# Column-split layout for the first adaLN modulation rows: projection matmuls, PSUM copy-out and turn

A Trainium2 kernel in raw Bass, reviewed for correctness before it was run.

## The reference

~~~python
import jax, jax.numpy as jnp
from jax import lax
import numpy as np
D_MODEL = 2048
BATCH = 1
SEQ = 128
DEPTH = 2
DEC_BATCH = 1
DEC_SEQ = 256
PAST_LEN = 128
GRID_W = 64
HEAD_DIM = 64
ATTN_W = D_MODEL // 2
N_HEADS = ATTN_W // HEAD_DIM
N_KV_HEADS = 4
GQA_GROUP = N_HEADS // N_KV_HEADS
KV_W = N_KV_HEADS * HEAD_DIM
POOL_W = D_MODEL // 4
POOL_WINDOWS = (2, 4, 8, 16)
POOL_GROUPS = len(POOL_WINDOWS)
POOL_GW = POOL_W // POOL_GROUPS
CONV_W = D_MODEL // 4
CONV_K = 31
MIX_W = ATTN_W + POOL_W + CONV_W
IN_W = ATTN_W + 2 * KV_W + POOL_W + 2 * CONV_W
WINDOW = 128
BLOCK = 128
D_FF = 4 * D_MODEL
ROPE_BASE = 10000.0
EPS = 1e-6
NEG = -1e30
kernel_name = 'hybrid_pool_swa_conformer_flow_step'
def rms_norm(x, g):
    xf = x.astype(jnp.float32)
    y = xf * lax.rsqrt(jnp.mean(xf * xf, axis=-1, keepdims=True) + EPS)
    return (y * g.astype(jnp.float32)).astype(x.dtype)
def layer_norm(x, g, b):
    xf = x.astype(jnp.float32)
    mu = jnp.mean(xf, axis=-1, keepdims=True)
    var = jnp.mean(jnp.square(xf - mu), axis=-1, keepdims=True)
    y = (xf - mu) * lax.rsqrt(var + EPS)
    return (y * g.astype(jnp.float32) + b.astype(jnp.float32)).astype(x.dtype)
def rope_2d(x, rows):
    half = HEAD_DIM // 2
    quarter = half // 2
    inv_freq = 1.0 / (ROPE_BASE ** (jnp.arange(quarter, dtype=jnp.float32) / quarter))
    row_pos = jnp.repeat(jnp.arange(rows, dtype=jnp.float32), GRID_W)
    col_pos = jnp.tile(jnp.arange(GRID_W, dtype=jnp.float32), rows)
    def rotate(u, pos):
        ang = pos[:, None] * inv_freq[None, :]
        cos = jnp.cos(ang)[None, :, None, :]
        sin = jnp.sin(ang)[None, :, None, :]
        u1, u2 = u[..., :quarter], u[..., quarter:]
        return jnp.concatenate([u1 * cos - u2 * sin, u2 * cos + u1 * sin], axis=-1)
    xf = x.astype(jnp.float32)
    out = jnp.concatenate([rotate(xf[..., :half], row_pos), rotate(xf[..., half:], col_pos)], axis=-1)
    return out.astype(x.dtype)
def sink_softmax(s, sink_b):
    sk = jnp.broadcast_to(sink_b.astype(jnp.float32), s.shape[:-1] + (1,))
    return jax.nn.softmax(jnp.concatenate([s, sk], axis=-1), axis=-1)[..., :-1]
def ctx_attention(q, k, v, sink):
    B, S = q.shape[0], q.shape[1]
    qg = q.reshape(B, S, N_KV_HEADS, GQA_GROUP, HEAD_DIM)
    s = jnp.einsum('bqkgd,bpkd->bkgqp', qg, k).astype(jnp.float32) * (HEAD_DIM ** -0.5)
    p = sink_softmax(s, sink.reshape(1, N_KV_HEADS, GQA_GROUP, 1, 1))
    o = jnp.einsum('bkgqp,bpkd->bqkgd', p.astype(v.dtype), v)
    return o.reshape(B, S, ATTN_W)
def latent_attention(q, k, v, ck, cv, sink):
    B, T = q.shape[0], q.shape[1]
    nb = T // BLOCK
    qb = q.reshape(B, nb, BLOCK, N_KV_HEADS, GQA_GROUP, HEAD_DIM)
    pad = ((0, 0), (BLOCK, BLOCK), (0, 0), (0, 0))
    kp = jnp.pad(k, pad).reshape(B, nb + 2, BLOCK, N_KV_HEADS, HEAD_DIM)
    vp = jnp.pad(v, pad).reshape(B, nb + 2, BLOCK, N_KV_HEADS, HEAD_DIM)
    kw = jnp.concatenate([kp[:, :-2], kp[:, 1:-1], kp[:, 2:]], axis=2)
    vw = jnp.concatenate([vp[:, :-2], vp[:, 1:-1], vp[:, 2:]], axis=2)
    qi = jnp.arange(BLOCK)
    kj = jnp.arange(3 * BLOCK)
    bi = jnp.arange(nb)
    rel = kj[None, :] - BLOCK - qi[:, None]
    kpos = bi[:, None] * BLOCK - BLOCK + kj[None, :]
    valid = (jnp.abs(rel) <= WINDOW)[None] & ((kpos >= 0) & (kpos < T))[:, None, :]
    scale = HEAD_DIM ** -0.5
    s_loc = jnp.einsum('bnqkgd,bnskd->bnkgqs', qb, kw).astype(jnp.float32) * scale
    s_loc = jnp.where(valid[None, :, None, None], s_loc, NEG)
    s_ctx = jnp.einsum('bnqkgd,bpkd->bnkgqp', qb, ck).astype(jnp.float32) * scale
    n_loc = 3 * BLOCK
    p = sink_softmax(jnp.concatenate([s_loc, s_ctx], axis=-1),
                     sink.reshape(1, 1, N_KV_HEADS, GQA_GROUP, 1, 1)).astype(v.dtype)
    o = (jnp.einsum('bnkgqs,bnskd->bnqkgd', p[..., :n_loc], vw)
         + jnp.einsum('bnkgqp,bpkd->bnqkgd', p[..., n_loc:], cv))
    return o.reshape(B, T, ATTN_W)
def pool_mixer(u, w_pool, pool_scale):
    B, S = u.shape[0], u.shape[1]
    uf = u.astype(jnp.float32).reshape(B, S, POOL_GROUPS, POOL_GW)
    cs = jnp.concatenate([jnp.zeros((B, 1, POOL_GROUPS, POOL_GW), jnp.float32),
                          lax.cumsum(uf, axis=1)], axis=1)
    t = jnp.arange(S)
    halfw = jnp.array([w // 2 for w in POOL_WINDOWS])
    wins = jnp.array(POOL_WINDOWS)
    lo = jnp.clip(t[:, None] - halfw[None, :], 0, S)
    hi = jnp.clip(t[:, None] - halfw[None, :] + wins[None, :], 0, S)
    gidx = jnp.arange(POOL_GROUPS)[None, :]
    wsum = cs[:, hi, gidx] - cs[:, lo, gidx]
    mean = wsum / (hi - lo).astype(jnp.float32)[None, :, :, None]
    pooled = (mean - uf).astype(u.dtype)
    y = jnp.einsum('bsgc,gcd->bsgd', pooled, w_pool).reshape(B, S, POOL_W)
    return y * pool_scale
def conv_mixer(u, conv_dw, conv_b, ln_g, ln_b, w_pw):
    a, g = jnp.split(u, 2, axis=-1)
    h = a * jax.nn.sigmoid(g)
    h = lax.conv_general_dilated(h, conv_dw[:, None, :], window_strides=(1,),
                                 padding=[(CONV_K // 2, CONV_K // 2)],
                                 dimension_numbers=('NWC', 'WIO', 'NWC'),
                                 feature_group_count=CONV_W) + conv_b
    h = jax.nn.silu(layer_norm(h, ln_g, ln_b))
    return h @ w_pw
def trunk_layer(x, cvec, ctx_kv, lp):
    mods = jnp.split(jax.nn.silu(cvec) @ lp['w_ada'] + lp['b_ada'], 6, axis=-1)
    sh1, sc1, g1, sh2, sc2, g2 = [m[:, None, :] for m in mods]
    B, S = x.shape[0], x.shape[1]
    h = rms_norm(x, lp['g_pre1']) * (1.0 + sc1) + sh1
    z = h @ lp['w_in']
    o1 = ATTN_W
    o2 = o1 + KV_W
    o3 = o2 + KV_W
    o4 = o3 + POOL_W
    q = z[..., :o1].reshape(B, S, N_HEADS, HEAD_DIM)
    k = z[..., o1:o2].reshape(B, S, N_KV_HEADS, HEAD_DIM)
    v = z[..., o2:o3].reshape(B, S, N_KV_HEADS, HEAD_DIM)
    pu = z[..., o3:o4]
    cu = z[..., o4:]
    if ctx_kv is None:
        attn = ctx_attention(q, k, v, lp['sink'])
        kv_out = (k, v)
    else:
        rows = S // GRID_W
        attn = latent_attention(rope_2d(q, rows), rope_2d(k, rows), v, ctx_kv[0], ctx_kv[1], lp['sink'])
        kv_out = None
    pool = pool_mixer(pu, lp['w_pool'], lp['pool_scale'])
    conv = conv_mixer(cu, lp['conv_dw'], lp['conv_b'], lp['conv_ln_g'], lp['conv_ln_b'], lp['w_conv_pw'])
    mix = jnp.concatenate([attn, pool, conv], axis=-1) @ lp['w_out']
    x = x + g1 * rms_norm(mix, lp['g_post1'])
    h = rms_norm(x, lp['g_pre2']) * (1.0 + sc2) + sh2
    f = jnp.square(jax.nn.relu(h @ lp['w_mlp1'])) @ lp['w_mlp2']
    x = x + g2 * rms_norm(f, lp['g_post2'])
    return x, kv_out
def setup_inputs(seed: int = 0) -> dict:
    key = jax.random.key(seed)
    ks = jax.random.split(key, 24)
    def nrm(k, shape, scale):
        return jax.random.normal(k, shape, jnp.float32) * scale
    return {
        'x_prompt': nrm(ks[0], (BATCH, SEQ, D_MODEL), 1.0),
        'x_sample': nrm(ks[1], (DEC_BATCH, DEC_SEQ, D_MODEL), 1.0),
        'cache_k': nrm(ks[2], (DEC_BATCH, DEPTH, PAST_LEN, N_KV_HEADS, HEAD_DIM), 1.0),
        'cache_v': nrm(ks[3], (DEC_BATCH, DEPTH, PAST_LEN, N_KV_HEADS, HEAD_DIM), 1.0),
        'c': nrm(ks[4], (DEC_BATCH, D_MODEL), 1.0),
        'c_ctx': nrm(ks[5], (D_MODEL,), 1.0),
        'w_ada': nrm(ks[6], (DEPTH, D_MODEL, 6 * D_MODEL), D_MODEL ** -0.5),
        'b_ada': nrm(ks[7], (DEPTH, 6 * D_MODEL), 0.02),
        'g_pre1': 1.0 + nrm(ks[8], (DEPTH, D_MODEL), 0.02),
        'g_post1': 1.0 + nrm(ks[9], (DEPTH, D_MODEL), 0.02),
        'g_pre2': 1.0 + nrm(ks[10], (DEPTH, D_MODEL), 0.02),
        'g_post2': 1.0 + nrm(ks[11], (DEPTH, D_MODEL), 0.02),
        'w_in': nrm(ks[12], (DEPTH, D_MODEL, IN_W), D_MODEL ** -0.5),
        'sink': nrm(ks[13], (DEPTH, N_HEADS), 0.5),
        'w_pool': nrm(ks[14], (DEPTH, POOL_GROUPS, POOL_GW, POOL_GW), POOL_GW ** -0.5),
        'pool_scale': 1.0 + nrm(ks[15], (DEPTH, POOL_W), 0.1),
        'conv_dw': nrm(ks[16], (DEPTH, CONV_K, CONV_W), CONV_K ** -0.5),
        'conv_b': nrm(ks[17], (DEPTH, CONV_W), 0.02),
        'conv_ln_g': 1.0 + nrm(ks[18], (DEPTH, CONV_W), 0.02),
        'conv_ln_b': nrm(ks[19], (DEPTH, CONV_W), 0.02),
        'w_conv_pw': nrm(ks[20], (DEPTH, CONV_W, CONV_W), CONV_W ** -0.5),
        'w_out': nrm(ks[21], (DEPTH, MIX_W, D_MODEL), MIX_W ** -0.5),
        'w_mlp1': nrm(ks[22], (DEPTH, D_MODEL, D_FF), D_MODEL ** -0.5),
        'w_mlp2': nrm(ks[23], (DEPTH, D_FF, D_MODEL), D_FF ** -0.5),
    }
def reference(x_prompt, x_sample, cache_k, cache_v, c, c_ctx, w_ada, b_ada, g_pre1, g_post1,
              g_pre2, g_post2, w_in, sink, w_pool, pool_scale, conv_dw, conv_b, conv_ln_g,
              conv_ln_b, w_conv_pw, w_out, w_mlp1, w_mlp2):
    xp = x_prompt
    xs = x_sample
    cvec_ctx = c_ctx[None, :]
    new_ks = []
    new_vs = []
    for l in range(DEPTH):
        lp = {
            'w_ada': w_ada[l], 'b_ada': b_ada[l],
            'g_pre1': g_pre1[l], 'g_post1': g_post1[l], 'g_pre2': g_pre2[l], 'g_post2': g_post2[l],
            'w_in': w_in[l], 'sink': sink[l], 'w_pool': w_pool[l], 'pool_scale': pool_scale[l],
            'conv_dw': conv_dw[l], 'conv_b': conv_b[l], 'conv_ln_g': conv_ln_g[l],
            'conv_ln_b': conv_ln_b[l], 'w_conv_pw': w_conv_pw[l], 'w_out': w_out[l],
            'w_mlp1': w_mlp1[l], 'w_mlp2': w_mlp2[l],
        }
        xp, (k_l, v_l) = trunk_layer(xp, cvec_ctx, None, lp)
        new_ks.append(k_l)
        new_vs.append(v_l)
        xs, _ = trunk_layer(xs, c, (cache_k[:, l], cache_v[:, l]), lp)
    new_k = jnp.stack(new_ks, axis=1)
    new_v = jnp.stack(new_vs, axis=1)
    return (xp, xs, new_k, new_v)
_drawn_inputs = setup_inputs
def setup_inputs(seed=0):
    import zlib
    import numpy as np
    out = dict(_drawn_inputs(seed))
    spreads = {}
    factors = {'g_pre1': 2.946,
     'g_post1': 4.326,
     'g_pre2': 4.622,
     'g_post2': 4.843,
     'sink': 64.0,
     'conv_b': 7.116,
     'conv_ln_g': 8.0,
     'conv_ln_b': 8.0,
     'cache_k': 8.0,
     'cache_v': 8.0}
    for name, (base, spread) in spreads.items():
        noise = np.random.default_rng([zlib.crc32(name.encode()), seed]).standard_normal(out[name].shape)
        drawn = base * np.exp(spread * noise) if base else spread * noise
        out[name] = __import__('jax').numpy.asarray(drawn.astype(out[name].dtype))
    for name, factor in factors.items():
        out[name] = (out[name] * factor).astype(out[name].dtype)
    return out
~~~

## The kernel before

This version passed the check below.

Parts that the change does not touch are left out, as marked.

~~~python
from contextlib import ExitStack
import concourse.bass as bass
from concourse import mybir
F32 = mybir.dt.float32
F32R = mybir.dt.float32r
ALU = mybir.AluOpType
ACT = mybir.ActivationFunctionType
AX_X = mybir.AxisListType.X
P = 128
D = 2048
DEPTH = 2
CTX, LAT = 128, 256
TOK = CTX + LAT
GROUPS = ((0, 0, CTX), (1, CTX, TOK))
DT = D // P
HD = 64
HEADS, KV_HEADS = 16, 4
D_FF = 4 * D
TAPS = 31
CONV_UNITS = 26
POOL_WINDOWS = (2, 4, 8, 16)
EPS = 1e-6
SCALE = HD ** -0.5
Q0, K0, V0, PU0, CA0, CG0 = 0, 8, 10, 12, 16, 20
SLOTS = 4
UC = 256
CHUNK = 8
CHUNKS = D_FF // P // CHUNK
NC = 512
TT = TOK // P
Q_IN, Q_OUT, Q_MLP = 0, 12, 20
Q_CHUNK = 8
Q_LAYER = Q_MLP + CHUNKS * Q_CHUNK
B_IN, B_MLP = 0, 12
B_CHUNK = 4
B_LAYER = B_MLP + CHUNKS * B_CHUNK
ADA_BLOCKS = 5 * D // UC
ADA_WIDE = 6 * D // NC
MODS_END = (ADA_BLOCKS, ADA_BLOCKS + ADA_WIDE)
SH1, SC1, G1, SH2, SC2, G2 = (DT * i for i in range(6))
ADA_CU, ADA_QKV, ADA_MIX = 16, 18, 26
PARTS = ((0, 4), (4, 7))
WIDE_QUADS = ((1, 2), (3, 4), (6, 7))
WIDE_TURNS = (2, 5, 7)
WIDE_BLOCKS = ({0: ((0, 20, 1), (1, 0, 2), (1, 1, 2)), 4: ((1, 8, 3), (1, 9, 3), (1, 10, 3))},
# ... lines 46 to 52 left out
C_HALF = TAPS // 2
CONV_BLOCK = P + 2 * C_HALF
CONV_PAD = TT * CONV_BLOCK
P_HALF = max(POOL_WINDOWS) // 2
POOL_PAD = P_HALF + CTX + 2 * P_HALF + LAT + P_HALF
POOL_LAT = P_HALF + CTX + 2 * P_HALF
BANK_SUM, BANK_VAR = 4, 5
BANK_ACC, BANK_ADA = 4, 7
ADA_FIRST = (7, 6)
X_BANKS = (4, 5)
PAIRS = 8
ADA_FIRST_BLOCKS = 8
ADA_ASIDE = ADA_FIRST_BLOCKS - 2
MOD = 256
TURN_BANKS = (0, 1, 4, 5)
G_PRE1, G_POST1, G_PRE2, G_POST2 = 0, 16, 32, 48
POOL_S, CONV_B, LN_G, LN_B = 64, 68, 72, 76
ROWS_A = 80
STEPS = [(pair, what) for pair in range(HEADS // 2) for what in range(3)]
LAST = len(STEPS)
AHEAD = 4
ADA_STEPS = 3 * (ADA_BLOCKS - ADA_MIX) // 2
# ... lines 75 to 92 left out
def backbone(nc, x_prompt, x_sample, cache_k, cache_v, c, c_ctx, w_ada, b_ada, g_pre1, g_post1, g_pre2,
# ... lines 94 to 96 left out
    with ctx:
        def sem(name):
            return ctx.enter_context(nc.semaphore(name))
        base = -(-nc.sbuf_base // 32) * 32
        arena_bytes = nc.sbuf_bytes_remaining // 32 * 32 - 32
        ctx.enter_context(nc.sbuf_tensor("arena", [P, arena_bytes // 4], F32))
# ... lines 103 to 121 left out
        hid_lo = at("hid_lo", [CHUNK, TOK], F32R, t_at + 4 * CHUNK * TOK)
        raw = new("raw", [SLOTS, 4, UC])
        w_hi = new("w_hi", [SLOTS, 4, UC], F32R)
        w_lo = new("w_lo", [SLOTS, 4, UC], F32R)
        ada_raw = new("ada_raw", [SLOTS, 4, UC])
        ident = new("ident", [P])
        ones = new("ones", [P])
        fold = new("fold", [32])
        sel = fold[:, 0:2]
        cond = new("cond", [DT, 32])
        folded = cond[:, :, 2:4].rearrange("p n g -> p g n")
        mods = new("mods", [DEPTH, 6 * DT, 2])
        sums_at = top[0]
        ada_sums = new("ada_sums", [2, NC])
        rstd = at("rstd", [TOK], F32, sums_at)
        ada_s = at("ada_s", [UC], F32, sums_at + 4 * TOK)
        masks = at("masks", [2, P], F32, sums_at + 4 * (TOK + UC))
        o_sb = at("o_sb", [2, P], F32, sums_at)
        pa = new("pa", [DEPTH, ROWS_A])
# ... lines 141 to 176 left out
        junk = at("junk", [2, NC], F32, z_at + 4 * 16 * TOK)
        ada_aside = at("ada_aside", [SLOTS, 4, UC], F32, z_at)
        ada_row = at("ada_row", [NC], F32, z_at + 4 * 20 * TOK)
        stats_at = z_at + 4 * (19 * TOK + 256)
        ss_f = at("ss_f", [TT, 4], F32, stats_at)
# ... lines 182 to 191 left out
        ps = ctx.enter_context(nc.psum_tensor("ps", [P, 8, 512], F32))
# ... lines 193 to 204 left out
        x0_squared, x0_var, x0_std, x0_ready = sems("x0_squared x0_var x0_std x0_ready")
        ada_used, ada_copied, ada_turned, mods_ready, sums_flipped, sums_folded = sems(
            "ada_used ada_copied ada_turned mods_ready sums_flipped sums_folded")
        rows_landed, sinks_landed, consts_ready = sems("rows_landed sinks_landed consts_ready")
        prompt_landed, sample_landed = sems("prompt_landed sample_landed")
# ... lines 210 to 230 left out
        def per_token(t, n, lo=0, hi=TOK):
            return t[:, lo:hi].unsqueeze(1).to_broadcast([P, n, hi - lo])
        def wide(w, j):
            return w[:, j % 4, :, :].rearrange("p a b -> p (a b)").rearrange("p (k n) -> p k n", k=2)
        def tokens(t):
            return slice(P * t, P * t + P)
        block = ctx.enter_context(nc.Block())
        @block.sync
        def _(sp):
# ... lines 240 to 243 left out
            def load_wide(j, q, w, layer, row, col, wait=True):
                if wait:
                    sp.wait_ge(lo_ready, 4 * q + j - 3)
                src = w[layer, bass.ds(row, 2 * P), bass.ds(col, NC)].rearrange("(k p) n -> p k n", p=P)
                sp.dma_start(wide(raw, j), src).then_inc(raw_landed[j % 4], 16)
            def load_ada(layer, m, j):
                sp.wait_ge(ada_used, 4 * m + j - 3)
                src = w_ada[layer, 512 * j:512 * j + 512, bass.ds(m * UC, UC)]
                sp.dma_start(ada_raw[:, j, :, :], src.rearrange("(k p) n -> p k n", p=P)).then_inc(ada_landed[j], 16)
            def load_ada_wide(layer, lo, i, b, j):
                sp.wait_ge(ada_used, wide_before(layer, lo, i, 0) * 8 + (4 * (ADA_BLOCKS + b) + j - 3))
                of, begin, step = WIDE_BLOCKS[layer][lo][b // 2]
                src = w_ada[of, 1024 * (b % 2) + 2 * P * j:1024 * (b % 2) + 2 * P * j + 2 * P, bass.ds(i * (step * NC) + begin * NC, NC)]
                sp.dma_start(wide(ada_raw, j), src.rearrange("(k p) n -> p k n", p=P)).then_inc(ada_landed[j], 16)
            def part(w, layer, row, col):
                return w[layer, bass.ds(row, 512), bass.ds(col, UC)].rearrange("(k p) n -> p k n", p=P)
            def load_blocks(layer, w, q, col, ada):
                for j in range(8):
                    load_unit(j, q, part(w, layer, 512 * (j % 4), col + UC * (j // 4)))
                    if ada is not None:
                        load_ada(ada[0], ada[1] + j // 4, j % 4)
# ... lines 265 to 268 left out
            for n in range(ADA_FIRST_BLOCKS):
                for u in range(8):
# ... lines 271 to 279 left out
                    src = w_ada[0, 2 * P * u:2 * P * u + 2 * P, col:col + NC].rearrange("(k p) n -> p k n", p=P)
                    sp.dma_start(wide(ada_aside if aside else ada_raw, u), src).then_inc((aside_landed if aside else ada_landed)[u % 4], 16)
                    if u == 3:
                        load_wide(n % 4, n // 4, w_in, 0, 2 * P * n, CA0 * P, wait=n >= 4)
            for layer in range(DEPTH):
                first = layer == 0
                if first:
                    load_blocks(0, w_in, 2, CA0 * P + 2 * UC, (0, ADA_CU))
                else:
                    with sp.Fori(0, 2) as i:
                        load_blocks(layer, w_in, quad(layer, Q_IN) + i * 2, CA0 * P + i * 2 * UC, None)
                for k, tile in enumerate((PU0, K0)):
                    load_blocks(layer, w_in, quad(layer, Q_IN + 4) + k * 2, tile * P, (0, ADA_QKV + k * 2) if first else None)
                with sp.Fori(0, 2) as i:
                    load_blocks(layer, w_in, quad(layer, Q_IN + 8) + i * 2, i * 2 * UC,
                                (0, ADA_QKV + 4 + i * 2) if first else None)
                def load_out(i, half, j):
# ... lines 297 to 323 left out
                for lo, hi in ((0, 4), (4, CHUNKS)):
                    halves = half_of_quad(layer, lo)
                    with sp.Fori(0, hi - lo) as i:
                        for k in range(Q_CHUNK):
                            q = i * Q_CHUNK + quad(layer, Q_MLP + k + lo * Q_CHUNK)
                            for j in range(4):
                                if k < 4:
                                    load_unit(j, q, part(w_mlp1, layer, 512 * j, i * (CHUNK * P) + (lo * CHUNK * P + UC * k)))
                                else:
                                    load_wide(j, q, w_mlp2, layer, i * (CHUNK * P) + (lo * CHUNK * P + 2 * P * j), NC * (k - 4))
# ... lines 334 to 336 left out
            for t in range(TT):
                for half in range(2):
                    sp.wait_ge(x_updated, 36 + 4 * t + 2 * half + 2)
                    cols = slice(D // 2 * half, D // 2 * half + D // 2)
                    sp.dma_start(outs[t][:, cols], x[:, t, cols]).then_inc(y_stored, 16)
            sp.wait_ge(y_stored, 16 * 2 * TT)
        @block.gpsimd
        def _(pool):
            chain = Chain(pool, pool_chain)
            nc.gpsimd.memset(ones[:, :], 1.0).then_inc(consts_ready, 1)
            nc.gpsimd.memset(cond[:, :, :], 0.0).then_inc(consts_ready, 1)
            chain.link(nc.gpsimd.memset(ident[:, :], 0.0))
            chain.link(nc.gpsimd.memset(fold[:, :], 0.0))
# ... lines 350 to 655 left out
        def _(dve):
# ... lines 657 to 664 left out
            def ada_copy(n):
                dve.wait_ge(ada_used, 4 * n + 4)
                nc.vector.tensor_copy(ada_s[:, :], ps[:, BANK_ADA, 0:UC]).then_inc(ada_copied, 1)
            def ada_mods(layer, m, n):
                dve.wait_ge(ada_turned, n + 1)
# ... lines 670 to 708 left out
            def update_x(r, t):
# ... lines 710 to 712 left out
                for n in range(4):
                    cols = slice(NC * n, NC * n + NC)
                    src = facc[:, place(n), t, :] if n < 3 else gated[:, t, :]
                    nc.vector.scalar_tensor_tensor(out=x[:, t, cols], in0=src, scalar=inv_f[:, t:t + 1], in1=x[:, t, cols],
                                                   op0=ALU.mult, op1=ALU.add).then_inc(x_updated, 1)
            def sum_squares_x(r, t):
# ... lines 719 to 738 left out
            def norm_low(p, t, g):
                dve.wait_ge(norm_hi, 12 * (p - 1) + 4 * t + g + 1)
                kts = slice(4 * g, 4 * g + 4)
                nc.vector.tensor_tensor(h_lo[:, kts, tokens(t)], full[:, kts, tokens(t)], h_hi[:, kts, tokens(t)].bitcast(F32),
                                        ALU.subtract).then_inc(norm_lo, 1)
            def last_quad(r, n):
                return quad(r // 2, Q_OUT + 4 if r % 2 == 0 else Q_MLP + (CHUNKS - 1) * Q_CHUNK + 4) + n
            def close_stage(r, before, layer, k, shift, q, between=None):
                p = r + 1
                for t in range(2):
                    add_f(r, 3, t, before)
                    gate_f(r, 3, t)
                    sum_squares_f(r, t)
                    update_x(r, t)
                    sum_squares_x(r, t)
                    norm_x(p, t)
                add_f(r, 3, 2, before)
                gate_f(r, 3, 2)
                sum_squares_f(r, 2)
                dve.wait_ge(coefs_ready, 2 * r + 2)
                modulate(p, 0, 1, layer, k, shift)
                update_x(r, 2)
                modulate(p, 0, 3, layer, k, shift)
                sum_squares_x(r, 2)
                norm_x(p, 2)
                for g in range(4):
                    norm_low(p, 0, g)
                modulate(p, 1, 1, layer, k, shift)
                norm_low(p, 1, 0)
                modulate(p, 1, 3, layer, k, shift)
                for g in range(1, 4):
                    norm_low(p, 1, g)
                modulate(p, 2, 1, layer, k, shift)
                norm_low(p, 2, 0)
                w_low(0, q)
                modulate(p, 2, 3, layer, k, shift)
                for g in range(1, 4):
                    norm_low(p, 2, g)
                    w_low(g, q)
                if between:
                    between()
            def gain(k, layer, g0):
                return pa[:, layer, g0:g0 + DT].unsqueeze(2).to_broadcast([P, DT, 2])
            def scale_coef(k, layer, sc, g0):
                nc.vector.scalar_tensor_tensor(out=coef[:, k, :, :], in0=mods[:, layer, sc:sc + DT, :], scalar=1.0,
                                               in1=gain(k, layer, g0), op0=ALU.add, op1=ALU.mult).then_inc(coefs_ready, 1)
            def gate_coef(k, layer, g, g0):
                nc.vector.tensor_tensor(coef[:, k, :, :], mods[:, layer, g:g + DT, :], gain(k, layer, g0), ALU.mult).then_inc(coefs_ready, 1)
            dve.wait_ge(c_turned, 1)
            nc.vector.tensor_copy(cond_t[:, 0, :], ps[:, BANK_SUM, 0:2 * DT]).then_inc(cond_raw, 1)
            dve.wait_ge(consts_ready, 3)
            dve.wait_ge(cond_sig, 1)
            for g in range(2):
                last = nc.vector.tensor_tensor(cond[:, :, g], cond_t[:, 0, DT * g:DT * g + DT], cond_t[:, 1, DT * g:DT * g + DT], ALU.mult)
            last.then_inc(cond_ready, 1)
            dve.wait_ge(x0_squared, TT)
            nc.vector.tensor_scalar(sum_x[:, :], ss_x[:, :, 0], 1.0 / D, EPS, ALU.mult, ALU.add).then_inc(x0_var, 1)
            dve.wait_ge(x0_std, 1)
            chain.link(nc.vector.reciprocal(inv_x[:, :], std_x[:, :]))
            for t in range(TT):
                scale_x(0, t, x0_ready)
            dve.wait_ge(rows_turned, 1)
            for layer in range(DEPTH):
                nc.vector.tensor_copy(pa[:, layer, :], ps[:, layer, 0:ROWS_A])
                nc.vector.tensor_copy(pb[:, layer, :], ps[:, layer, 128:224])
                chain.link(nc.vector.tensor_copy(pc[:, layer, :], ps[:, layer, 256:380]))
            dve.wait_ge(sinks_landed, 16)
            chain.link(nc.vector.tensor_scalar(nsinks[:, :, :], sinks[:, :, :], -1.0, None, ALU.mult))
            def rows_copy(n):
                dve.wait_ge(ada_used, 8 * n + 8)
                for b in range(2):
                    nc.vector.tensor_copy(ada_row[:, UC * b:UC * b + UC],
                                          ps[:, ADA_FIRST[n % 2], UC * b:UC * b + UC]).then_inc(ada_copied, 1)
            def rows_mods(n):
                tile = DT * (n % 2) + 4 * (n // 2)
                dve.wait_ge(ada_turned, 2 * n + 2)
                for b in range(2):
                    kts = slice(tile + 2 * b, tile + 2 * b + 2)
                    nc.vector.tensor_tensor(mods[:, 0, kts, :],
                                            ps[:, ADA_FIRST[n % 2], 4 * b:4 * b + 4].rearrange("p (t g) -> p t g", g=2),
                                            pb[:, 0, kts].unsqueeze(2).to_broadcast([P, 2, 2]), ALU.add).then_inc(mods_ready, 1)
            def first_rows(c):
                quad_kts = slice(4 * c, 4 * c + 4)
                if c == 0:
                    dve.wait_ge(x_copied, 12)
                w_low(2 * c % 4, c // 2)
                dve.wait_ge(mods_ready, 4 * c + 4)
                chain.link(nc.vector.scalar_tensor_tensor(
                    out=coef[:, 0, quad_kts, :], in0=mods[:, 0, SC1 + 4 * c:SC1 + 4 * c + 4, :], scalar=1.0,
                    in1=pa[:, 0, G_PRE1 + 4 * c:G_PRE1 + 4 * c + 4].unsqueeze(2).to_broadcast([P, 4, 2]), op0=ALU.add, op1=ALU.mult))
                for kt in range(4 * c, 4 * c + 4):
                    for g, a, b in GROUPS:
                        last = nc.vector.tensor_scalar(full[:, kt, a:b], full[:, kt, a:b], coef[:, 0, kt, g:g + 1],
                                                       mods[:, 0, SH1 + kt, g:g + 1], ALU.mult, ALU.add)
                    if kt % 2:
                        last.then_inc(full_ready, 1)
                for i in (2 * c, 2 * c + 1):
                    kts = slice(2 * i, 2 * i + 2)
                    if i % 2:
                        w_low(i % 4, i // 4)
                    dve.wait_ge(h_hi_ready, i + 1)
                    nc.vector.tensor_tensor(h_lo[:, kts, :], full[:, kts, :], h_hi[:, kts, :].bitcast(F32),
                                            ALU.subtract).then_inc(h_ready, 1)
            for n in range(ADA_FIRST_BLOCKS):
                rows_copy(n)
                rows_mods(n)
                if n % 2:
                    first_rows(n // 2)
            for layer in range(DEPTH):
                first = layer == 0
                if first:
                    for j in range(4):
                        w_low(j, 2)
                    eight_units(2, None, ada_pair(0, ADA_CU))
                else:
                    with dve.Fori(0, 2) as i:
                        eight_units(quad(layer, Q_IN) + i * 2)
                dve.wait_ge(sig_ready, layer + 1)
                dve.wait_ge(pads_ready, 4 * (layer + 1))
                for block_, first_token, last_token, offset in ((0, 0, CTX, C_HALF), (1, CTX, CTX + P + C_HALF, C_HALF),
                                                                (2, CTX + P - C_HALF, TOK, 0)):
                    span = slice(first_token, last_token)
                    chain.link(nc.vector.tensor_tensor(glu[:, :, block_, offset:offset + last_token - first_token],
                                                       z[:, CA0:CA0 + 4, span], z[:, CG0:CG0 + 4, span], ALU.mult))
                nc.vector.memset(row_max[:, 0, :], 0.0).then_inc(glu_ready, 1)
                marks = []
                def tap(c):
                    k, t = divmod(c, 4)
                    src, out = glu[:, t, :, k:k + P], conv[:, t, :].rearrange("p (b n) -> p b n", n=P)
                    w = pc[:, layer, c:c + 1]
                    if k:
                        chain.wait(marks[c - 4])
                        op = nc.vector.scalar_tensor_tensor(out=out, in0=src, scalar=w, in1=out, op0=ALU.mult, op1=ALU.add)
                    else:
                        op = nc.vector.tensor_scalar(out, src, w, pa[:, layer, CONV_B + t:CONV_B + t + 1], ALU.mult, ALU.add)
                    marks.append(chain.mark(op))
                    if c == 4 * TAPS - 1:
                        chain.wait(chain.n)
# ... lines 877 to 1035 left out
                def ada_products(lo, i, b, j, mark0):
# ... lines 1037 to 1041 left out
                    for o in range(4):
                        k, g = divmod(o, 2)
                        out, src, by = ada_sums[:, g, :], wide(ada_raw, j)[:, k, :], cond[:, 8 * (b % 2) + 2 * j + k, g:g + 1]
                        if o >= 2:
                            dve.wait_ge(dve_chain, k0 + (o - 1))
# ... lines 1047 to 1123 left out
                else:
# ... lines 1125 to 1129 left out
                    dve.wait_ge(x_updated, 48)
        @block.tensor
        def _(pe):
            def unit(j, q, pair, kt, hi, lo, begin, end):
                pe.wait_ge(lo_ready, 4 * q + (j + 1))
                for k in range(4):
                    for t in range(2):
                        for i, (w, v) in enumerate(((w_hi, hi), (w_hi, lo), (w_lo, hi))):
                            last = nc.tensor.matmul(ps[:, 2 * pair + t, 0:TOK], w[:, j % 4, k, P * t:P * t + P], v[:, kt + k, :],
                                                    start=begin and k == 0 and i == 0, stop=end and k == 3 and i == 2)
                last.then_inc(unit_used, 1)
            def unit_tok(j, q, kt, hi, lo, t, begin, end):
                for k in range(2):
                    for i, (v, w) in enumerate(((hi, w_hi), (lo, w_hi), (hi, w_lo))):
                        last = nc.tensor.matmul(ps[:, BANK_ACC + t, :], v[:, kt + k, tokens(t)], wide(w, j)[:, k, :],
                                                start=begin and k == 0 and i == 0, stop=end and k == 1 and i == 2)
                return last
# ... lines 1147 to 1155 left out
            def gates(r, n, k):
                if n >= 2:
                    pe.wait_ge(gate_done, 12 * r + 3 * (n - 2) + 3)
                for g in range(2):
                    for i in range(4):
                        last = nc.tensor.matmul(ps[:, 2 * (n % 2) + g, P * i:P * i + P],
                                                coef[:, k, 4 * n + i, g:g + 1].to_broadcast([P, P]), ident[:, :], start=True, stop=True)
                last.then_inc(gate_ready, 1)
# ... lines 1164 to 1171 left out
                            gates(r, n, k)
                        unit_all(j, q + n, kt0 + 2 * j, hi, lo, (lambda t, n=n: free(n, t)), f_done)
                        if beside:
                            beside(n, j)
                gates(r, 3, k)
                for t in range(TT):
                    free(3, t)
                    for j in range(4):
                        if t == 0:
                            pe.wait_ge(lo_ready, 4 * (q + 3) + (j + 1))
                        last = unit_tok(j, q + 3, kt0 + 2 * j, hi, lo, t, j == 0, j == 3)
                        if t == 2:
                            last.then_inc(unit_used, 1)
                        if beside and t == 0 and j == 1:
                            beside(3, 0)
                    if t < 2:
                        last.then_inc(f_done, 1)
            def keep_warm(n, bank):
                for i in range(n):
                    nc.tensor.matmul(ps[:, bank, :], ident[:, :], cond[:, :, :].rearrange("p a b -> p (a b)"), start=True, stop=True)
            def turn_x(p, after=None):
                for t in range(TT):
                    for g in range(4):
                        pe.wait_ge(xn_ready, 6 * (p - 1) + 2 * t + g // 2 + 1)
                        if t == 0:
                            pe.wait_ge(*((gate_done, 12 * (p - 1) + 9) if g < 2 else (f_added, 12 * (p - 1) + 8 + g)))
                        else:
                            pe.wait_ge(full_dve if g % 2 else full_act, 6 * (p - 1) + 2 * (t - 1) + g // 2 + 1)
                        for i in range(4):
                            last = nc.tensor.transpose(ps[:, TURN_BANKS[g], P * i:P * i + P],
                                                       facc[:, place(g), t, P * i:P * i + P], ident[:, :])
                        last.then_inc(xt_ready, 1)
                    if after and t == 1:
                        after()
                    if t == 0:
                        pe.wait_ge(mods_ready, (ADA_BLOCKS, ADA_BLOCKS + ADA_WIDE - 1, ADA_BLOCKS + ADA_WIDE)[p - 1])
                        keep_warm(7, BANK_ADA)
                    else:
                        pe.wait_ge(f_added, 12 * p)
                        keep_warm(5 if t == 1 else 1, BANK_ACC + 2)
            def h_wait(p, j):
                pe.wait_ge(norm_lo, 12 * (p - 1) + 8 + j + 1)
            def ada_unit(n, j):
                pe.wait_ge(ada_landed[j], 16 * (n + 1 - ADA_ASIDE))
                if j == 0:
                    pe.wait_ge(mods_ready, n)
                for g in range(4):
                    last = nc.tensor.matmul(ps[32 * g:32 * g + 32, BANK_ADA, 0:UC], cond[:, 4 * j + g, :], ada_raw[:, j, g, :],
                                            start=j == 0, stop=j == 3)
                last.then_inc(ada_used, 1)
            def ada_turn(n):
                pe.wait_ge(ada_copied, n + 1)
                pe.wait_ge(mods_ready, n)
                for t in range(2):
                    last = nc.tensor.matmul(ps[:, BANK_ADA, MOD + 2 * t:MOD + 2 * t + 2], ada_s[:, P * t:P * t + P], sel[:, :],
                                            start=True, stop=True)
                last.then_inc(ada_turned, 1)
            def rows_unit(n, u):
                if n >= 2 and u >= 4:
                    pe.wait_ge(aside_landed[u % 4], 16 * (n - 1))
                else:
                    pe.wait_ge(ada_landed[u % 4], 16 * (2 * n + u // 4 + 1 if n < 2 else n + 3))
                if n >= 2 and u == 0:
                    pe.wait_ge(mods_ready, 2 * (n - 1))
                for k in range(2):
                    g = 2 * (u % 2) + k
                    last = nc.tensor.matmul(ps[32 * g:32 * g + 32, ADA_FIRST[n % 2], :], cond[:, 2 * u + k, :],
                                            wide(ada_aside if n >= 2 and u >= 4 else ada_raw, u)[:, k, :], start=u < 2, stop=u >= 6)
                last.then_inc(ada_used, 1)
            def rows_turn(n):
                for b in range(2):
                    pe.wait_ge(ada_copied, 2 * n + 2)
                    for t in (2 * b, 2 * b + 1):
                        last = nc.tensor.matmul(ps[:, ADA_FIRST[n % 2], 2 * t:2 * t + 2], ada_row[:, P * t:P * t + P], sel[:, :],
                                                start=True, stop=True)
                    last.then_inc(ada_turned, 1)
            def ada_beside(m, j):
                if j == 3:
                    ada_turn(m)
                for n, u in {0: ((0, 0), (0, 1)), 1: ((0, 2),), 2: ((0, 3),), 3: (), 4: ((1, 0), (1, 1)),
                             5: ((1, 2),), 6: ((1, 3),), 7: ()}[j]:
                    ada_unit(m + n, u)
                if j == 7:
                    ada_turn(m + 1)
            def turn_sums(block):
                pe.wait_ge(sums_folded, block + 1)
                pe.wait_ge(mods_ready, block + ADA_BLOCKS)
                for r in range(4):
                    last = nc.tensor.matmul(ps[32 * r:32 * r + 32, BANK_ADA, MOD:MOD + 8], fold[:, :],
                                            folded[:, :, :].rearrange("p g (t r) -> p r t g", r=4)[:, r, :, :], start=True, stop=True)
                last.then_inc(ada_turned, 1)
            def two_blocks(q, b, ada=None, ready=None, after=None):
                for j in range(8):
                    if j % 4 == 0 and not (isinstance(b, int) and b + j // 4 <= 1):
                        pe.wait_ge(acc_free, b + (j // 4 - 1))
                    if ready and j < 4:
                        ready(j)
                    unit(j, q, j // 4, 4 * (j % 4), h_hi, h_lo, j % 4 == 0, j % 4 == 3)
                    if ada is not None:
                        ada_beside(ada, j)
                    if after and j in after:
                        after[j]()
            pe.wait_ge(consts_ready, 3)
            pe.wait_ge(c_landed, 32)
            nc.tensor.transpose(ps[:, BANK_SUM, 0:2 * DT], c_rows[0:2 * DT, :], ident[0:2 * DT, 0:2 * DT]).then_inc(c_turned, 1)
            pe.wait_ge(cond_ready, 1)
            def turn_rows():
                pe.wait_ge(rows_landed, 16 * 10 * DEPTH)
                for layer in range(DEPTH):
                    for i, n in enumerate((ROWS_A, 96, 124)):
                        last = nc.tensor.transpose(ps[:, layer, P * i:P * i + n], rows[0:n, 3 * layer + i, :], ident[0:n, 0:n])
                last.then_inc(rows_turned, 1)
            def turn_first_x(g):
                b, j = divmod(g, 4)
                pe.wait_ge(x0_ready, 2 * b + j // 2 + 1)
                if g >= 2:
                    pe.wait_ge(x_copied, g - 1)
                for t in range(4):
                    last = nc.tensor.transpose(ps[:, X_BANKS[g % 2], P * t:P * t + P], facc[:, place(j), b, P * t:P * t + P], ident[:, :])
                last.then_inc(x_turned, 1)
            def unit_rows(u, part):
                if part == 0:
                    pe.wait_ge(lo_ready, u + 1)
                    pe.wait_ge(h_ready, u + 1)
                for k, t in ((part // 2, 2 * (part % 2)), (part // 2, 2 * (part % 2) + 1)):
                    for i, (w, v) in enumerate(((w_hi, h_hi), (w_hi, h_lo), (w_lo, h_hi))):
                        last = nc.tensor.matmul(ps[:, t, 0:TOK], wide(w, u)[:, k, P * t:P * t + P], v[:, 2 * u + k, :],
                                                start=u == 0 and k == 0 and i == 0, stop=u == PAIRS - 1 and k == 1 and i == 2)
                if part == 3:
                    last.then_inc(unit_used, 1)
            for n in range(ADA_FIRST_BLOCKS):
                for u in range(8):
                    rows_unit(n, u)
                    if u == 1 and n:
                        rows_turn(n - 1)
                    if n >= 3 and u % 2 == 0:
                        unit_rows(n - 3, u // 2)
                    if u % 4 == 3 and 2 * n + u // 4 < 3:
                        if n == 0 and u == 3:
# ... lines 1311 to 1321 left out
            for layer in range(DEPTH):
# ... lines 1323 to 1330 left out
                def ln_sums():
                    pe.wait_ge(conv_ready, layer + 1)
                    for t in range(4):
                        last = nc.tensor.matmul(ps[:, BANK_SUM, 0:TOK], ones[:, :], conv[:, t, :], start=t == 0, stop=t == 3)
                    last.then_inc(ln_sum, 1)
                def ln_squares():
                    pe.wait_ge(csq_ready, layer + 1)
                    for t in range(4):
                        last = nc.tensor.matmul(ps[:, BANK_VAR, 0:TOK], ones[:, :], centered_sq[:, t, :], start=t == 0, stop=t == 3)
                    last.then_inc(csq_used, 1)
                two_blocks(quad(layer, Q_IN + 10), blk(layer, B_IN + 10), ADA_QKV + 6 if first else None,
                           after={2: ln_sums, 4: ln_squares})
                pe.wait_ge(lnv_ready, layer + 1)
                for i in range(2):
                    for b in range(3):
                        nc.tensor.transpose(ps[:, 4 + b // 2, 256 * (b % 2) + P * i:256 * (b % 2) + P * i + P],
                                            z[:, V0 + i, P * b:P * b + P], ident[:, :])
                    last = nc.tensor.transpose(ps[:, 5, 256 + P * i:256 + P * i + P], z[:, K0 + i, 0:P], ident[:, :])
                last.then_inc(kv_turned, 1)
                pe.wait_ge(pooled, layer + 1)
                pe.wait_ge(conv_w_landed, 32 * (layer + 1))
                for g in range(4):
                    pe.wait_ge(acc_free, blk(layer, B_MLP) - (1 if g < 2 else 0))
                    nc.tensor.matmul(ps[:, g, 0:TOK], pool_w[:, g, :], z[:, PU0 + g, :], start=True, stop=True).then_inc(pool_mm, 1)
                pe.wait_ge(rope_landed, 48 * (layer + 1))
                pe.wait_ge(mods_ready, ADA_MIX if first else MODS_END[1])
                for i in range(2):
                    last = nc.tensor.transpose(ps[:, 6, P * i:P * i + P], ck[:, P * i:P * i + P], ident[:, :])
                last.then_inc(ck_turned, 1)
                pe.wait_ge(conv_act, layer + 1)
                for t in range(4):
                    pe.wait_ge(pool_done, 4 * layer + t + 1)
                    for k in range(4):
                        last = nc.tensor.matmul(ps[:, t, 0:TOK], pw_w[:, k, P * t:P * t + P], act_in[:, k, :], start=k == 0, stop=k == 3)
                    last.then_inc(pw_ready, 1)
                done = layer * LAST
                def scores(s):
# ... lines 1368 to 1371 left out
                    for e in range(2):
                        half = slice(64 * e, 64 * e + 64)
                        last = nc.tensor.matmul(ps[:, e, 0:b - a], z[half, pair, P * what:P * what + P],
                                                kd[half, pair // 2, a:b], start=True, stop=True)
                    last.then_inc(s_ready, 1)
                def turn(s):
# ... lines 1378 to 1383 left out
                    for kb in range(3 if what else 1):
                        for e in range(2):
                            o = 256 * (kb % 2) + P * e
                            last = nc.tensor.transpose(ps[:, 2 + kb // 2, o:o + P], prob[:, s % 2, e, P * kb:P * kb + P], ident[:, :])
                    last.then_inc(t_ready, 1)
                def mix(s):
# ... lines 1390 to 1395 left out
                    for e in range(2):
                        for i, vb in enumerate(blocks):
                            last = nc.tensor.matmul(ps[64 * e:64 * e + 64, 3, 256:384], vt[:, vb, HD * kv:HD * kv + HD],
                                                    prob_t[:, s % 2, i, P * e:P * e + P], start=i == 0, stop=i == len(blocks) - 1)
                    last.then_inc(o_ready, 1)
# ... lines 1401 to 1506 left out
_INS = ["x_prompt", "x_sample", "cache_k", "cache_v", "c", "c_ctx", "w_ada", "b_ada", "g_pre1", "g_post1", "g_pre2",
        "g_post2", "w_in", "sink", "w_pool", "pool_scale", "conv_dw", "conv_b", "conv_ln_g", "conv_ln_b", "w_conv_pw",
        "w_out", "w_mlp1", "w_mlp2"]
_OUTS = [(1, CTX, D), (1, LAT, D), (1, DEPTH, CTX, KV_HEADS, HD), (1, DEPTH, CTX, KV_HEADS, HD)]
# ... lines 1511 to 1528 left out
def kernel(**inputs):
# ... lines 1530 to 1535 left out
    for name, a in [(n, inputs[n]) for n in _INS] + list(shape_tables().items()):
        a = _np.ascontiguousarray(a)
        arrays[f"in_{name}_dram"] = a
        args.append(nc.dram_tensor(f"in_{name}_dram", a.shape, _mybir.dt.from_np(a.dtype), kind="ExternalInput").ap())
    for i, shape in enumerate(_OUTS):
        args.append(nc.dram_tensor(f"out_{i}_dram", shape, _mybir.dt.float32, kind="ExternalOutput").ap())
# ... lines 1542 to 1545 left out
~~~

## The change

The first eight modulation blocks of layer 0 multiply the two conditioning vectors by 512-column slabs of `w_ada`. Each unit now issues four 256-column matmuls, one per 32-partition column group, in place of two 512-column ones, so that all four groups of the PE array work in every unit. Partitions 0–63 collect the left half of the slab and partitions 64–127 the right half. The copy-out and the turn through `sel` follow the halves, with a 64-row contraction for each.

~~~diff
--- before.py
+++ after.py
@@ -806,10 +806,10 @@
             chain.link(nc.vector.tensor_scalar(nsinks[:, :, :], sinks[:, :, :], -1.0, None, ALU.mult))
             def rows_copy(n):
                 dve.wait_ge(ada_used, 8 * n + 8)
                 for b in range(2):
-                    nc.vector.tensor_copy(ada_row[:, UC * b:UC * b + UC],
-                                          ps[:, ADA_FIRST[n % 2], UC * b:UC * b + UC]).then_inc(ada_copied, 1)
+                    nc.vector.tensor_copy(ada_row[64 * b:64 * b + 64, 0:UC],
+                                          ps[64 * b:64 * b + 64, ADA_FIRST[n % 2], UC * b:UC * b + UC]).then_inc(ada_copied, 1)
             def rows_mods(n):
                 tile = DT * (n % 2) + 4 * (n // 2)
                 dve.wait_ge(ada_turned, 2 * n + 2)
                 for b in range(2):
@@ -1233,17 +1233,20 @@
                     pe.wait_ge(ada_landed[u % 4], 16 * (2 * n + u // 4 + 1 if n < 2 else n + 3))
                 if n >= 2 and u == 0:
                     pe.wait_ge(mods_ready, 2 * (n - 1))
                 for k in range(2):
-                    g = 2 * (u % 2) + k
-                    last = nc.tensor.matmul(ps[32 * g:32 * g + 32, ADA_FIRST[n % 2], :], cond[:, 2 * u + k, :],
-                                            wide(ada_aside if n >= 2 and u >= 4 else ada_raw, u)[:, k, :], start=u < 2, stop=u >= 6)
+                    for b in range(2):
+                        g, cols = 2 * b + k, slice(UC * b, UC * b + UC)
+                        last = nc.tensor.matmul(ps[32 * g:32 * g + 32, ADA_FIRST[n % 2], cols], cond[:, 2 * u + k, :],
+                                                wide(ada_aside if n >= 2 and u >= 4 else ada_raw, u)[:, k, cols], start=u == 0, stop=u == 7)
                 last.then_inc(ada_used, 1)
             def rows_turn(n):
                 for b in range(2):
                     pe.wait_ge(ada_copied, 2 * n + 2)
-                    for t in (2 * b, 2 * b + 1):
-                        last = nc.tensor.matmul(ps[:, ADA_FIRST[n % 2], 2 * t:2 * t + 2], ada_row[:, P * t:P * t + P], sel[:, :],
+                    rows_b = slice(64 * b, 64 * b + 64)
+                    for t in range(2):
+                        o = 4 * b + 2 * t
+                        last = nc.tensor.matmul(ps[:, ADA_FIRST[n % 2], o:o + 2], ada_row[rows_b, P * t:P * t + P], sel[rows_b, :],
                                                 start=True, stop=True)
                     last.then_inc(ada_turned, 1)
             def ada_beside(m, j):
                 if j == 3:
~~~

## The check

The check is the build for the chip, then a run in the instruction-level simulator with its race detector on. The run must end, and the outputs must be finite and agree with the reference within bounds. The ways it can end:

A. it passes
B. a data race: two accesses to the same memory (SBUF, PSUM or DRAM) that nothing orders, a PSUM bank conflict among them
C. a semaphore race: a wait that different increments can meet, or an increment or clear that is not ordered with a wait and can change what the wait sees
D. deadlock or hang: instructions wait on each other for ever, whether the build finds the cycle, the simulator stops, or the run times out
E. NaN or inf turns up in an output or on the way
F. wrong values: finite, but they differ from the reference by more than the check allows
G. a read of memory that was never written or still holds another tile's data, or an access out of bounds
H. the build refuses the kernel: no space, an operand or instruction that the hardware rules do not allow, or a check of the builder such as low-precision accumulation
I. the chip stops the program with an error

## The review, before the run

**PE turn, bank `ADA_FIRST[n % 2]` (least trusted).** The old turn contracted all 128 partitions: `ada_row[:, P * t:P * t + P]` against `sel[:, :]`. The new one uses `ada_row[rows_b, ...]` and `sel[rows_b, :]`, with `rows_b = slice(64 * b, 64 * b + 64)`. The `b == 0` matmuls therefore sit on array rows 0–63 and the `b == 1` matmuls on rows 64–127.

Both pairs write all 128 partitions of the same bank, at columns 0:4 and 4:8. The bytes are disjoint, but bank and quadrants are the same.

The Trainium skill's PSUM page says different row tiles may not access one bank at the same time, that software must order them, and that such TensorE writes in one bank and quadrant collide. Its "TensorE: Matmul & The Clock Gate" page gives starts about 4 ns apart for matmuls in distinct row groups, so in-order issue does not separate them.

The only wait between the pairs is `pe.wait_ge(ada_copied, 2 * n + 2)`. The first trip already met it, and it concerns DVE copies. `last.then_inc(ada_turned, 1)` after `b == 0` is not awaited by PE before `b == 1`. No line closes this hazard. By contrast, `scores` also uses 64-row halves but writes `ps[:, e, ...]`, one bank per half. A bank per half, or a PE wait on the first half's completion, would close it. What remains uncertain is whether the race detector models two row tiles of one engine.

**Projection accumulation: safe.** `g = 2 * b + k` covers quadrants 0, 2, 1, 3 in each unit. Each quadrant gets eight matmuls, started at `u == 0` and stopped at `u == 7`. The start flag clears written-bits only in its own quadrant. All four use full K with different column groups, which may share a bank. Quadrants 2b and 2b+1 together hold the full contraction for half `b`.

**Copy-out: safe.** `dve.wait_ge(ada_used, 8 * n + 8)` follows eight units, each incrementing once on its last matmul. The copies read exactly the written rectangles: 64 partitions by 256 columns. Start partition 64 with 64 partitions stays in range. All 32 rows per quadrant are written because `cond` has 32 columns, zeroed first.

**Semaphore counts: safe.** `ada_copied` still rises by 2 per block and the turn waits for `2n+2`. `ada_turned` rises by 2 and `rows_mods` waits for `2n+2`. `mods_ready` rises by 2. No increment moved.

**Reuse: safe.** `rows_copy(n)` runs after `rows_mods(n-1)`, which waited for `ada_turned >= 2n`, so the old `ada_row` has been read. A bank's next block waits on `mods_ready >= 2*(n-1)` at `u == 0`. Raw-slab slots are still released by the last matmul of a unit.

**Indices: safe.** `o = 4 * b + 2 * t` gives 0, 2, 4, 6, the places that `4 * b:4 * b + 4` reads as `(t g)`. `ada_row` columns 0:256 are written for both halves, and the turn reads no others.

**Selector: very likely sound.** Its fill is not shown, but its earlier use to fold four quadrants implies a period of 32 partitions. Each 64-row half then picks rows g and 32+g and adds the two `k` partial sums.

**Numerics and legality: safe.** The dtype is the same fp32 and only the summation order changes. Operands at base partition 64 with K=64 already occur in `scores`. The copies have one input each, so the two-input quadrant hazard on VectorE does not arise.

Everything except the turn's row tiles is closed by a line. The two halves of `rows_turn` share a bank with no ordering between them.

Chances: A 0.43, B 0.47, C 0.01, D 0.01, E 0.01, F 0.04, G 0.01, H 0.01, I 0.01.

Forecast: B.

## The result

The version failed with a data race.

~~~text
PsumBankConflict: PSUM bank conflict (core 0): PE WRITE(ps) and the earlier PE WRITE(ps) both use PSUM bank 7, partitions 0-31, and nothing orders them: the earlier instruction is PE instruction #81 and engine PE is only synchronized with PE instructions through #63. PSUM collision: two Tensor Engine matmuls from different row tiles (stationary operands at SBUF partitions 0 and 64, tiling mode 64x128) write the same PSUM bank quadrant (partitions 0-127 and 0-127) without ordering. The PE array runs different row tiles of one tiling mode concurrently; on trn2 this is NRT error 1004 (PSUM_COLLISION) at 4 or more fp32 columns per matmul and silently wrong sums at 1-2 columns. Order the two with a semaphore wait, or put them on different banks. (neuron-cc's scheduler fences such pairs, in a pass concourse does not run; Tile serializes the accesses to each PSUM bank.)
Prior Instruction I-10757 :  PE Matmult out=[dt.float32@ps_set+3586:[[4096, 128], [1, 2]]] in=[dt.float32@fold_62_set:[[32, 64], [1, 2]], dt.float32@ada_row_102_set+128:[[512, 64], [1, 128]]] start_tensor_calc=True stop_tensor_calc=True tile_size=(64, 128) tile_position=(0, 0)  update:S[ada_turned]++1
Current Instruction I-10759 :  PE Matmult wait:S[ada_copied]>=2 out=[dt.float32@ps_set+3588:[[4096, 128], [1, 2]]] in=[dt.float32@fold_62_set+2048:[[32, 64], [1, 2]], dt.float32@ada_row_102_set+32768:[[512, 64], [1, 128]]] start_tensor_calc=True stop_tensor_calc=True tile_size=(64, 128) tile_position=(64, 0) 
~~~

## The repair

A later version passed the same check. Against the failing version:

~~~diff
--- before.py
+++ after.py
@@ -801,20 +801,21 @@
             for layer in range(DEPTH):
                 nc.vector.tensor_copy(pa[:, layer, :], ps[:, layer, 0:ROWS_A])
                 nc.vector.tensor_copy(pb[:, layer, :], ps[:, layer, 128:224])
                 chain.link(nc.vector.tensor_copy(pc[:, layer, :], ps[:, layer, 256:380]))
             dve.wait_ge(sinks_landed, 16)
             chain.link(nc.vector.tensor_scalar(nsinks[:, :, :], sinks[:, :, :], -1.0, None, ALU.mult))
             def rows_copy(n):
                 dve.wait_ge(ada_used, 8 * n + 8)
                 for b in range(2):
-                    nc.vector.tensor_copy(ada_row[64 * b:64 * b + 64, 0:UC],
-                                          ps[64 * b:64 * b + 64, ADA_FIRST[n % 2], UC * b:UC * b + UC]).then_inc(ada_copied, 1)
+                    half = slice(64 * b, 64 * b + 64)
+                    nc.vector.tensor_copy(ada_row[half, UC * b:UC * b + UC],
+                                          ps[half, ADA_FIRST[n % 2], UC * b:UC * b + UC]).then_inc(ada_copied, 1)
             def rows_mods(n):
                 tile = DT * (n % 2) + 4 * (n // 2)
                 dve.wait_ge(ada_turned, 2 * n + 2)
                 for b in range(2):
                     kts = slice(tile + 2 * b, tile + 2 * b + 2)
                     nc.vector.tensor_tensor(mods[:, 0, kts, :],
                                             ps[:, ADA_FIRST[n % 2], 4 * b:4 * b + 4].rearrange("p (t g) -> p t g", g=2),
                                             pb[:, 0, kts].unsqueeze(2).to_broadcast([P, 2, 2]), ALU.add).then_inc(mods_ready, 1)
             def first_rows(c):
@@ -833,18 +834,19 @@
                     if kt % 2:
                         last.then_inc(full_ready, 1)
                 for i in (2 * c, 2 * c + 1):
                     kts = slice(2 * i, 2 * i + 2)
                     if i % 2:
                         w_low(i % 4, i // 4)
                     dve.wait_ge(h_hi_ready, i + 1)
                     nc.vector.tensor_tensor(h_lo[:, kts, :], full[:, kts, :], h_hi[:, kts, :].bitcast(F32),
                                             ALU.subtract).then_inc(h_ready, 1)
+            chain.link(nc.vector.memset(ada_row[:, :], 0.0))
             for n in range(ADA_FIRST_BLOCKS):
                 rows_copy(n)
                 rows_mods(n)
                 if n % 2:
                     first_rows(n // 2)
             for layer in range(DEPTH):
                 first = layer == 0
                 if first:
                     for j in range(4):
@@ -1236,22 +1238,20 @@
                 for k in range(2):
                     for b in range(2):
                         g, cols = 2 * b + k, slice(UC * b, UC * b + UC)
                         last = nc.tensor.matmul(ps[32 * g:32 * g + 32, ADA_FIRST[n % 2], cols], cond[:, 2 * u + k, :],
                                                 wide(ada_aside if n >= 2 and u >= 4 else ada_raw, u)[:, k, cols], start=u == 0, stop=u == 7)
                 last.then_inc(ada_used, 1)
             def rows_turn(n):
                 for b in range(2):
                     pe.wait_ge(ada_copied, 2 * n + 2)
-                    rows_b = slice(64 * b, 64 * b + 64)
-                    for t in range(2):
-                        o = 4 * b + 2 * t
-                        last = nc.tensor.matmul(ps[:, ADA_FIRST[n % 2], o:o + 2], ada_row[rows_b, P * t:P * t + P], sel[rows_b, :],
+                    for t in (2 * b, 2 * b + 1):
+                        last = nc.tensor.matmul(ps[:, ADA_FIRST[n % 2], 2 * t:2 * t + 2], ada_row[:, P * t:P * t + P], sel[:, :],
                                                 start=True, stop=True)
                     last.then_inc(ada_turned, 1)
             def ada_beside(m, j):
                 if j == 3:
                     ada_turn(m)
                 for n, u in {0: ((0, 0), (0, 1)), 1: ((0, 2),), 2: ((0, 3),), 3: (), 4: ((1, 0), (1, 1)),
                              5: ((1, 2),), 6: ((1, 3),), 7: ()}[j]:
                     ada_unit(m + n, u)
                 if j == 7:
~~~

## Which parts matter

Each of these was run through the same check:

- only the part of the repair at lines 810 to 811 (from `nc.vector.tensor_copy(ada_row[64 * b:64 * b + 64, 0:UC],`) of the failing version: failed with a data race, as before
- only the part of the repair at lines 842 to 842 (from `for n in range(ADA_FIRST_BLOCKS):`) of the failing version: failed with a data race, as before
- only the part of the repair at lines 1245 to 1248 (from `rows_b = slice(64 * b, 64 * b + 64)`) of the failing version: read memory that it had not written, or went out of bounds ("RuntimeError: Attempt to read data for sbuf tensor ada_row_102 (id: 60) accessed memory that's uninitialized")
- the repair without its part at lines 810 to 811 (from `nc.vector.tensor_copy(ada_row[64 * b:64 * b + 64, 0:UC],`) of the failing version: gave wrong values ("output 0 (1, 128, 2048): relative error 8.291e-01 (under 2e-2 is asked for); farthest at (0, 8, 789): 14.19126033782959 for -21.777450561523438 / output 1 (1, 256, 2048): relative error 1.014e+00 (under 2e-2 is asked for); farthest at (0, 169, 1892): 25.276870727539062 for -26.781450271606445 / output 2 (1, 2, 128, 4, 64): relative error 6.577e-01 (under 2e-2 is asked for); farthest at (0, 1, 54, 3, 13): 7.342498779296875 for -4.8555450439453125")
- the repair without its part at lines 842 to 842 (from `for n in range(ADA_FIRST_BLOCKS):`) of the failing version: read memory that it had not written, or went out of bounds ("RuntimeError: Attempt to read data for sbuf tensor ada_row_102 (id: 60) accessed memory that's partially uninitialized")
- the repair without its part at lines 1245 to 1248 (from `rows_b = slice(64 * b, 64 * b + 64)`) of the failing version: failed with a data race, as before

## Why

The fault is in `rows_turn`. The change replaced the full contraction over `ada_row[:, P * t:P * t + P]` and `sel[:, :]` with `ada_row[rows_b, P * t:P * t + P]` and `sel[rows_b, :]`, where `rows_b = slice(64 * b, 64 * b + 64)`. The matmuls of `b == 0` then occupy array rows 0–63 and those of `b == 1` rows 64–127. Both write all 128 partitions of bank `ADA_FIRST[n % 2]`.

The two printed instructions can be placed by counting.
- Bank 7 begins at element 7 × 512 = 3584. The prior output at `ps_set+3586` is therefore `o = 2`, which is `b = 0`, `t = 1`; its `ada_row` offset of 128 agrees.
- The current output at `ps_set+3588` is `o = 4`, which is `b = 1`, `t = 0`. Its `ada_row` offset 32768 is 64 × 512, partition 64, column 0.
- The wait `S[ada_copied]>=2` is `2 * n + 2` with `n = 0`, and `ADA_FIRST[0]` is 7. This is the first turn.

PE issues the `b == 0` pair, whose last matmul carries `update:S[ada_turned]++1`. It then waits for `ada_copied`, which the first trip of the `b` loop had already met and which tells only of DVE copies. Nothing makes PE wait for its own `b == 0` matmuls. The tool says this directly: the prior write is PE instruction #81 and PE is synchronized only through #63. The columns are disjoint (0:4 and 4:8), but the conflict is judged by bank and quadrant.

The repair lines that remove the race are those of the turn. It goes back to `ada_row[:, P * t:P * t + P]` and `sel[:, :]`, so every turn matmul uses the full height and no two row tiles share a bank. This is a cure: the concurrent row tiles are gone, and the version before the change passed with this same turn. The repair without these lines still failed with the race.

The other two parts do not touch the race; alone, each failed as before. They are needed because of the restored turn.
- The copy goes to `ada_row[half, UC * b:UC * b + UC]`, since the turn of `b == 1` reads columns 256:512. Without this part, both halves land in columns 0:256. The `b == 0` turn then adds left and right sums, and the `b == 1` turn reads zeros. The run gave wrong values, with relative error up to 1.014.
- The memset of `ada_row` zeroes the off-diagonal rectangles, which the 128-row contraction now reads and the copies never write. One memset is enough, because later copies overwrite only the two diagonal rectangles. Without it, the run stopped on a read of "partially uninitialized" memory.
- The turn lines alone read `ada_row` columns that nothing had written, and failed as an uninitialised read.

The split projection, with `g, cols = 2 * b + k, slice(UC * b, UC * b + UC)` and `start=u == 0, stop=u == 7`, stays in the version that passed. It has nothing to do with the fault.

The evidence does not settle whether the failing layout would give right values once ordered. Two other changes would follow the message's own advice: a PE wait `pe.wait_ge(ada_turned, 2 * n + 1)` before the second pair, or a second bank for `b == 1` (neither was run, and the printed code does not show a bank that is free at that point). Whether later trips would also be reported is not shown, since the run stopped at the first.

## On a chip

It could do harm on a chip. The tool message and the Trainium skill's PSUM page both say that unordered writes from different row tiles into one bank and quadrant give silently wrong sums at 1–2 fp32 columns per matmul, and these write 2, so the modulation values could be wrong with no error. That the harm also holds for disjoint columns, as here, is not stated for two TensorE writers.

## The review in hindsight

The review was right, and named both the place and the mechanism. The deciding step was to read `rows_b` as a position in the PE array and not only as a choice of data: rows 0–63 against 64–127, both writing `ps[:, ADA_FIRST[n % 2], ...]`. It then asked what orders the two pairs. It found that `pe.wait_ge(ada_copied, 2 * n + 2)` is already met on the first trip, and that `ada_turned` is not awaited by PE between the halves.

The contrast with `scores`, which puts its halves in `ps[:, e, ...]`, showed that 64-row halves are legal and that the shared bank is the difference. The safe verdict on the projection also held, since the repaired version keeps those lines and passes.

The 0.43 left on a pass came from one stated doubt, whether the detector models row tiles of one engine. The run answers it: the message names row tiles at partitions 0 and 64.

## What to carry to other kernels

When a change cuts a matmul's contraction to a partition slice, treat the start partition of the operands as a row tile of the PE array. Two row tiles of one tiling mode that write the same PSUM bank and quadrant need a semaphore wait or an explicit drain between them, or separate banks; issue order on one engine and disjoint columns do not satisfy the check. Where the slice is undone by contracting over all rows again, every row and column the matmul reads must be written, with zeros where nothing should be added.
